# A change to a kernel

A Trainium2 kernel in raw Bass for eight cores. Each change is traced through the code before it is run; then its result is given, and at the end why.

## The inputs

From the reference program:

~~~python
D_MODEL = 1024
BATCH = 4
SEQ = 8192
DEPTH = 1
HEAD_DIM = D_MODEL // 16
N_ATTN_HEADS = 12
N_GMLP_GROUPS = 4
GMLP_DIM = HEAD_DIM
ATTN_WIDTH = N_ATTN_HEADS * HEAD_DIM
GMLP_WIDTH = N_GMLP_GROUPS * GMLP_DIM
MIX_WIDTH = ATTN_WIDTH + GMLP_WIDTH
IN_WIDTH = 3 * ATTN_WIDTH + 2 * GMLP_WIDTH
CHUNK = 128
BLOCK = 128
DILATED_PATTERNS = ((128, 1), (512, 4), (2048, 16))
D_FF = 4 * D_MODEL
EPS = 1e-6
def setup_inputs(seed: int = 0) -> dict:
    key = jax.random.key(seed)
    ks = jax.random.split(key, 16)
    f32 = jnp.float32
    nrm = lambda k, shape, scale: jax.random.normal(k, shape, f32) * scale
    G, C = N_GMLP_GROUPS, GMLP_DIM
    return {
        "x": nrm(ks[0], (BATCH, SEQ, D_MODEL), 1.0),
        "norm1_g": 1.0 + nrm(ks[1], (DEPTH, D_MODEL), 0.02),
        "w_in": nrm(ks[2], (DEPTH, D_MODEL, IN_WIDTH), D_MODEL ** -0.5),
        "sgu_ln_g": 1.0 + nrm(ks[3], (DEPTH, G, C), 0.02),
        "sgu_ln_b": nrm(ks[4], (DEPTH, G, C), 0.02),
        "sgu_w": nrm(ks[5], (DEPTH, G, CHUNK, CHUNK), CHUNK ** -0.5),
        "sgu_b": 1.0 + nrm(ks[6], (DEPTH, G, CHUNK), 0.02),
        "attn_out_g": 1.0 + nrm(ks[7], (DEPTH, ATTN_WIDTH), 0.02),
        "gmlp_out_g": 1.0 + nrm(ks[8], (DEPTH, GMLP_WIDTH), 0.02),
        "w_out": nrm(ks[9], (DEPTH, MIX_WIDTH, D_MODEL), MIX_WIDTH ** -0.5),
        "norm2_g": 1.0 + nrm(ks[10], (DEPTH, D_MODEL), 0.02),
        "w_ff1": nrm(ks[11], (DEPTH, D_MODEL, D_FF), D_MODEL ** -0.5),
        "w_ff2": nrm(ks[12], (DEPTH, D_FF, D_MODEL), D_FF ** -0.5),
        "final_norm_g": 1.0 + nrm(ks[13], (D_MODEL,), 0.02),
    }
~~~

## The kernel

This version passes the check below. Parts that the changes do not touch are left out, as marked.

~~~python
import math
import numpy as np
import concourse.bass as bass
import concourse.mybir as mybir
from concourse.bass_utils import run_bass_kernel_spmd
F32 = mybir.dt.float32
BF16 = mybir.dt.bfloat16
AF = mybir.ActivationFunctionType
ALU = mybir.AluOpType
AX = mybir.AxisListType
EPS = 1e-6
PATTERNS = (1, 4, 16)
# ... lines 13 to 44 left out
def ticks(keys, step=1):
    return {k: (i + 1) * step for i, k in enumerate(keys)}
def build_program():
    nc = bass.Bass("TRN2", target_bir_lowering=False)
    def din(name, shape):
        return nc.dram_tensor(name, shape, F32, kind="ExternalInput").ap()
# ... lines 51 to 58 left out
    w_ff1 = din("w_ff1", [8, 128, 8, 512])
    w_ff2 = din("w_ff2", [2, 8, 128, 4, 512])
# ... lines 61 to 72 left out
    w1s = nc.dram_tensor("w1s", [8, 128, 8, 512], BF16, kind="Internal").ap()
    w2s = nc.dram_tensor("w2s", [2, 8, 128, 4, 512], BF16, kind="Internal").ap()
# ... lines 75 to 205 left out
    ss_done, rs_done, xs_done, xtr_done = sem("ss_done"), sem("rs_done"), sem("xs_done"), sem("xtr_done")
    hnT_act, hnT_dve = sem("hnT_act"), sem("hnT_dve")
    wuz_in = sem("wuz_in")
    wk_in, wv_in = [sem("wk_in%d" % i) for i in range(6)], [sem("wv_in%d" % i) for i in range(2)]
    h_mm, h_act, h_dve = sem("h_mm"), sem("h_act"), sem("h_dve")
    khs_out = [sem("khs_out%d" % i) for i in range(2)]
    vrs_out = [sem("vrs_out%d" % i) for i in range(2)]
    wsT_done, rows_mm, rows_done, bb_done, ones1_done = sem("wsT_done"), sem("rows_mm"), sem("rows_done"), sem("bb_done"), sem("ones1_done")
    uz_mm, gelu_done = sem("uz_mm"), sem("gelu_done")
    zsq_done, msum_done, qsum_done, mean_done, m2_done = sem("zsq_done"), sem("msum_done"), sem("qsum_done"), sem("mean_done"), sem("m2_done")
    var_done, rsl_done, zsub_done, zn_done = sem("var_done"), sem("rsl_done"), sem("zsub_done"), sem("zn_done")
    mix_mm, lngm_done, addb_done = sem("mix_mm"), sem("lngm_done"), sem("addb_done")
    gmn_done, rg_done, gst_done = sem("gmn_done"), sem("rg_done"), sem("gst_done")
    gst_out = sem("gst_out")
    wqk_in = [sem("wqk_in%d" % i) for i in range(2)]
    wt_in = [sem("wt_in%d" % i) for i in range(2)]
    vones_done = sem("vones_done")
    w1s_out = [sem("w1s_out%d" % i) for i in range(8)]
    w2s_out = [sem("w2s_out%d" % i) for i in range(8)]
    kss_out = [sem("kss_out%d" % i) for i in range(2)]
    kh_in = [sem("kh_in%d" % i) for i in range(2)]
    v_in = [[sem("v_in%d_%d" % (i, j)) for j in range(5)] for i in range(2)]
    fill_mm, pj_done = sem("fill_mm"), sem("pj_done")
    qk_mm, exp_done, bias_done, pv_mm, acc_done = sem("qk_mm"), sem("exp_done"), sem("bias_done"), sem("pv_mm"), sem("acc_done")
    lnd_done, rec_done, attn_done = sem("lnd_done"), sem("rec_done"), sem("attn_done")
    att_out = sem("att_out")
    wof_in, wo_done = [sem("wof_in%d" % i) for i in range(2)], sem("wo_done")
    mixT_in = [sem("mixT_in%d" % i) for i in range(2)]
    g2_in, gf_in = sem("g2_in"), sem("gf_in")
    x_in = [sem("x_in%d" % i) for i in range(8)]
    sq_done, lnra_done, ra_done = sem("sq_done"), sem("lnra_done"), sem("ra_done")
    lnA_done, uz_done, lnv_done = sem("lnA_done"), sem("uz_done"), sem("lnv_done")
    lnrg_done, ln2_done, lnf_done = sem("lnrg_done"), sem("ln2_done"), sem("lnf_done")
    h1_done, ss2_done, r2_done, hn2_done, hn2T_done = sem("h1_done"), sem("ss2_done"), sem("r2_done"), sem("hn2_done"), sem("hn2T_done")
    W1_in = [sem("W1_in%d" % i) for i in range(NW1)]
    W2_in = [sem("W2_in%d" % i) for i in range(NW2)]
    ff1_mm, relu_done, aT_done, ff2_mm, h2_done = sem("ff1_mm"), sem("relu_done"), sem("aT_done"), sem("ff2_mm"), sem("h2_done")
    ssf_done, ssft_done, rf_done, ot_done = sem("ssf_done"), sem("ssft_done"), sem("rf_done"), sem("ot_done")
    out_sem = [sem("out_st%d" % i) for i in range(2)]
    def group(j):
        return j % 3, j // 3
    def x_dst(a):
        kind, r = group(a // 4)
        kb = r * 4 + a % 4
        if kind == 2:
            return hnTh[r % 2][:, :, a % 4 * 128:(a % 4 + 1) * 128]
        return (hnT0, hnT1)[kind][:, :, kb * 128:(kb + 1) * 128]
    def group_wait(eng, j):
        eng.wait_ge(hnT_act, 2 * j + 2)
# ... lines 255 to 265 stand in the diff
    def h_tiles(J):
        v = lambda j: [("v", j, r, half) for r in range(4) for half in range(2)]
        if 0 <= J - 1 < 12 and (J - 1) not in GG_IX:
            t = [("k", J - 1, m) for m in range(6)] + v(J - 1)
            return [t[0:4], t[4:7], t[7:11], t[11:14]]
        if J - 4 in GG_IX:
            return [v(J - 4)[2 * i:2 * i + 2] for i in range(4)]
        return [[], [], [], []]
    HT = [t for J in range(15) for ts in h_tiles(J) for t in ts]
    HT_IX = {k: i for i, k in enumerate(HT)}
    VG = [t[1] for t in HT if t[0] == "v" and t[2:] == (0, 0)]
    VG_IX = {j: i for i, j in enumerate(VG)}
    def h_left(eng, h):
        if h % 2 == 0:
            eng.wait_ge(h_act, h // 2 + 1)
        else:
            eng.wait_ge(h_dve, h // 2 + 1)
    def h_dst(eng, k, h):
        bank = 2 + h % 2
        if k[0] == "k":
            rnd, m = group(k[1])[1], k[2]
            if rnd >= 1:
                eng.wait_ge(khs_out[m // 3], 16 * rnd)
            return hst[m // 3][:, m % 3, :], ps[:, bank, :]
        g = VG_IX[k[1]]
        if g >= 2:
            eng.wait_ge(vrs_out[g % 2], 16 * (g // 2))
        return vst[g % 2][:, 3 * k[3]:3 * k[3] + 3, k[2], :], ps[:, bank, 0:384].rearrange("p (q c) -> p q c", c=128)
    UZ = []
    for J in range(16):
        if 0 <= J - 4 < 12 and (J - 4) in GG_IX:
            UZ.append(("gt", J - 4, 0))
        if 0 <= J - 1 < 12 and (J - 1) in GG_IX:
            UZ += [("uz", J - 1, i) for i in range(4)]
    UZ_IX = {k: i for i, k in enumerate(UZ)}
    UZ_N = ticks([k for k in UZ if k[0] == "uz"])
    def uz_left(eng, n):
        k = UZ[n]
        if k[0] == "uz":
            eng.wait_ge(uz_done, UZ_N[k])
        else:
            eng.wait_ge(gst_done, GG_IX[k[1]] + 1)
    SLOTS = [(P, k) for P in range(12) for k in range(24)]
    PJ = [(kk, t) for t in range(4) for kk in (1, 0)]
    NF = 8
    def prologue_items(T, q):
        items = []
        b, half = divmod(q, 2)
# ... lines 314 to 318 left out
    def slot_fill(P, k):
# ... lines 320 to 322 left out
        elif k % 3 == 0 and P < 11:
# ... lines 324 to 354 left out
    def fill_left(eng, k):
        if k[0] == "pj":
            eng.wait_ge(pj_done, PJ_N[k])
        elif k[0] == "sm":
            eng.wait_ge(lnra_done, k[1] + 1)
            eng.wait_ge(lnrg_done, k[1] + 1)
        elif k in H1_N:
            eng.wait_ge(h1_done, H1_N[k])
        elif k[0] == "th":
            eng.wait_ge(hn2T_done, TH_N[k])
        else:
            eng.wait_ge(relu_done, k[1] * 32 + k[2] + 1)
    def v_parts(Q):
        return 5 if PATTERNS[Q % 3] == 4 else 2
    V_IN = {(Q, i): 16 * len([R for R in range(Q % 2, Q + 1, 2) if i < v_parts(R)]) for Q in range(36) for i in range(v_parts(Q))}
    def w1_buf(n):
        return n % NW1
    W1_N = {n: 16 * (n // NW1 + 1) for n in range(64)}
    def f1_bank(f):
        return (4, 5, 0, 1, 2, 3)[f % 6]
    def f1_wait(eng, T, f):
        if (T, f) in F1_IX:
            eng.wait_ge(ff1_mm, F1_IX[(T, f)] + 1)
        else:
            eng.wait_ge(fill_mm, FILL_IX[("f1", T, f, 0)] + 1)
    def q_groups(d):
        if d == 1:
            return [[(0, 16 + 4 * g + j) for j in range(4)] for g in range(4)]
        if d == 4:
            return [[(r, 4 + j) for j in range(4)] for r in range(4)]
        return [[(4 * g + j, 1) for j in range(4)] for g in range(4)]
    def qk_tiles(d, u):
        (r, b), (r1, b1) = q_groups(d)[u // 2][2 * (u % 2):2 * (u % 2) + 2]
        if r1 == r:
            return [(r, b - 1, 0, b, 1), (r, b, 128, b, 2), (r, b1, 384, b1, 1)]
        return [(r, b - 1, 0, b, 1), (r, b, 128, b, 1), (r1, b1 - 1, 256, b1, 1), (r1, b1, 384, b1, 1)]
    def pv_tiles(d, u):
        (r, b), (r1, b1) = q_groups(d)[u // 2][2 * (u % 2):2 * (u % 2) + 2]
        if r1 == r:
            return [(r, b, 128, 0, 2, True, False), (r, b - 1, 0, 0, 1, False, True), (r, b1, 384, 1, 1, False, True)]
        return [(r, b - 1, 0, 0, 1, True, False), (r, b, 128, 0, 1, False, True),
                (r1, b1 - 1, 256, 1, 1, True, False), (r1, b1, 384, 1, 1, False, True)]
    def queries(t, d, r, b, n):
        if d == 1:
            return t[:, b * 128:(b + n) * 128]
        if d == 4:
            return t[:, b * 512:(b + n) * 512].rearrange("p (c r i) -> p r c i", r=4, i=8)[:, r, :, :]
        return t[:, :].rearrange("p (c r i) -> p r c i", r=16, i=8)[:, r, :, :]
# ... lines 403 to 408 stand in the diff
            kb = r * 4 + a % 4
            src = x_halo if kind == 2 else x_own
            row0 = kb * 128 + (2048 if kind == 1 else 0)
            if a >= 4:
                sp.wait_ge(ss_done, a - 3)
                sp.wait_ge(xs_done, a - 3)
            sp.dma_start(out=xt[a % 4][:], in_=src[row0:row0 + 128, :]).then_inc(xt_in[a % 4], 16)
        def store_k(rnd, i):
            for m in range(3 * i, 3 * i + 3):
                h_left(sp, HT_IX[("k", 3 * rnd + 2, m)])
            sp.dma_start(out=khs[:, rnd, 3 * i:3 * i + 3, :], in_=hst[i][:]).then_inc(khs_out[i], 16)
        def store_v(j):
            h_left(sp, HT_IX[("v", j, 3, 0)])
            h_left(sp, HT_IX[("v", j, 3, 1)])
            kind, r = group(j)
            row0 = r * 512 + (2048, 4096, 0)[kind]
            sp.dma_start(out=vrs[:, row0:row0 + 512, :].rearrange("q (n r) c -> n q (r c)", r=4),
                         in_=vst[VG_IX[j] % 2][:].rearrange("n q r c -> n q (r c)")).then_inc(vrs_out[VG_IX[j] % 2], 16)
        def store_gate(j):
            G = GG_IX[j]
            sp.wait_ge(gst_done, G + 1)
            sp.dma_start(out=mixs[row_tile(j), :, 6:8, :], in_=gst[:]).then_inc(gst_out, 16)
        sp.dma_start(out=g1bc[:], in_=g1_d).then_inc(g1_in, 16)
        for a in range(4):
            load_x_tile(a)
        for i, (dst, src) in enumerate(((wsf, ws_d), (tri, tri_d), (lng, lng_d), (lnb, lnb_d), (bsT, bs_d))):
            sp.dma_start(out=dst[:], in_=src).then_inc(gconst_in[i], 16)
        sp.dma_start(out=hm[:], in_=hmask_d).then_inc(hm_in, 16)
        sp.dma_start(out=gcol[:], in_=gcol_d).then_inc(gcol_in, 16)
        for J in range(16):
            for i in range(4):
                n = J * 4 + i
                if n + 4 < 48:
                    load_x_tile(n + 4)
                if i >= 2 and J in (3, 6, 9, 12):
                    store_k(J // 3 - 1, i - 2)
                if i == 0 and 1 <= J < 15:
                    j = J - 2 if J - 2 in VG_IX and J - 2 not in GG_IX else J - 5
                    if j in VG_IX:
                        store_v(j)
                if i == 2 and J - 4 in GG_IX:
                    store_gate(J - 4)
        def load_k(P):
            s, p = divmod(P, 6)
            if s == 0:
                src = khs[:, :, p, :]
            else:
                sp.wait_ge(kss_out[P % 2], 48)
                src = kss[p].rearrange("q (t n) -> q t n", n=512)
            sp.dma_start(out=kT[P % 2][:, 0:2048].rearrange("p (t n) -> p t n", n=512), in_=src).then_inc(kh_in[P % 2], 16)
        def load_v(Q):
# ... lines 460 to 469 left out
            elif d == 1:
# ... lines 471 to 481 left out
        def issue_w1(T, g):
            n = T * 8 + g
            if n < 8:
                sp.wait_ge(w1s_out[g], 16)
            if n >= NW1:
                f1_wait(sp, (n - NW1) // 8, (n - NW1) % 8 * 4 + 3)
            sp.dma_start(out=W1b[w1_buf(n)][:], in_=w1s[g]).then_inc(W1_in[w1_buf(n)], 16)
        def issue_w2(T, u):
            n = T * 16 + u
            h, g = units2[u]
            if n < 16:
                sp.wait_ge(w2s_out[g], 16 * (h + 1))
            if n >= NW2:
                sp.wait_ge(ff2_mm, (n - NW2 + 1) * 4)
            sp.dma_start(out=W2b[n % NW2][:], in_=w2s[h, g]).then_inc(W2_in[n % NW2], 16)
# ... lines 497 to 506 left out
        sp.wait_ge(ss_done, 48)
# ... lines 508 to 514 left out
        for P in range(12):
# ... lines 516 to 595 left out
        sp.wait_ge(out_sem[1], 256)
    def pool_program(gp):
        def z_center(j):
            G = GG_IX[j]
            zv = guz[group(j)[0]][:, :, 256:512].rearrange("p b (g c) -> p b g c", c=64)
            gp.wait_ge(mean_done, G + 1)
            gp.wait_ge(zsq_done, G + 1)
            gp.tensor_tensor(out=zv, in0=zv, in1=mean[:, G % 2, :].rearrange("p (b g) -> p b g", g=4).unsqueeze(3).broadcast_to([128, 4, 4, 64]),
                             op=ALU.subtract).then_inc(zsub_done, 1)
        def gate_shift(j):
            G = GG_IX[j]
            gp.wait_ge(lngm_done, G + 1)
            if G == 0:
                gp.wait_ge(bb_done, 4)
            gp.tensor_tensor(out=mb[:], in0=mb[:], in1=bb[:, :].unsqueeze(1).broadcast_to([128, 4, 256]), op=ALU.add).then_inc(addb_done, 1)
        def gate(j):
            G = GG_IX[j]
            gp.wait_ge(addb_done, G + 1)
            if G >= 1:
                gp.wait_ge(uz_mm, UZ_IX[("gt", GG[G - 1], 0)] + 1)
            gp.tensor_tensor(out=gmn[:], in0=mb[:], in1=guz[group(j)[0]][:, :, 0:256], op=ALU.mult).then_inc(gmn_done, 1)
        def load_weights(P):
            if P >= 2:
                gp.wait_ge(fill_mm, FILL_IX[("pj", P - 2, 0, 3)] + 1)
            gp.dma_start(out=wqk[P % 2][:], in_=w_qk[P % 6]).then_inc(wqk_in[P % 2], 16)
        def load_bias(P):
            if P >= 2:
                gp.wait_ge(bias_done, (P - 1) * 24)
            p = P % 6
            gp.dma_start(out=wt[P % 2][:], in_=wtab_d[:, 2 * p:2 * p + 2]).then_inc(wt_in[P % 2], 16)
        def square_attn(T):
            gp.wait_ge(mixT_in[T % 2], 16 * (T // 2 + 1))
            if T > 0:
                gp.wait_ge(fill_mm, FILL_IX[("sm", T - 1, 0, 0)] + 1)
            gp.tensor_tensor(out=sq[:], in0=mixT[T % 2][:], in1=mixT[T % 2][:], op=ALU.mult).then_inc(sq_done, 1)
        def square_relu(T, f):
            n = T * 32 + f
            if T > 0 and f == 0:
                gp.wait_ge(ff2_mm, T * 64)
            gp.wait_ge(relu_done, n + 1)
            gp.tensor_tensor(out=aT[:, f, :], in0=rl[n % 2][:], in1=rl[n % 2][:], op=ALU.mult).then_inc(aT_done, 1)
        gp.dma_start(out=ident[:], in_=ident_d).then_inc(ident_in, 16)
        gp.memset(ones1[:], 1.0).then_inc(ones1_done, 1)
        gp.wait_ge(ss_done, 1)
        gp.dma_start(out=wuz[:], in_=w_uz).then_inc(wuz_in, 16)
        for p in range(6):
            gp.wait_ge(ss_done, 5 + p)
            gp.dma_start(out=wk[:, p], in_=w_qk[p, :, 1]).then_inc(wk_in[p], 16)
# ... lines 644 to 661 stand in the diff
            gp.tensor_copy(out=v_ones(i, 0), in_=hm[:, :].unsqueeze(1).broadcast_to([128, 17, 64])).then_inc(vones_done, 1)
            gp.memset(v_ones(i, 1), 1.0).then_inc(vones_done, 1)
        gp.wait_ge(xs_done, 48)
        gp.wait_ge(ss_done, 48)
        load_bias(0)
        gp.wait_ge(hm_in, 16)
        mask_ones(0)
        for i in range(2):
            gp.wait_ge(khs_out[i], 64)
        load_bias(1)
        for i in range(2):
            gp.wait_ge(vrs_out[i], 96)
        mask_ones(1)
        for P in range(12):
            if 1 <= P < 11:
                load_weights(P + 1)
                load_bias(P + 1)
# ... lines 679 to 694 stand in the diff
            if P == 9:
                square_attn(0)
            if P == 11:
                square_attn(1)
        for T in range(8):
            for f in range(32):
                square_relu(T, f)
            if T + 2 < 8:
                square_attn(T + 2)
    def pe_program(pe):
        def transpose_x(a):
            pe.wait_ge(xs_done, a + 1)
            if a == 0:
                pe.wait_ge(ident_in, 16)
            if a >= 2:
                if a % 2 == 0:
                    pe.wait_ge(hnT_act, a // 2)
                else:
                    pe.wait_ge(hnT_dve, a // 2)
            for c in range(8):
                i = pe.transpose(psB[:, 6 + a % 2, c * 128:(c + 1) * 128], xs[a % 3][:, c * 128:(c + 1) * 128], ident[:])
            i.then_inc(xtr_done, 1)
        def row_sums():
            pe.wait_ge(wsT_done, 1)
            pe.wait_ge(ones1_done, 1)
            for g in range(4):
                m = pe.matmul(ps[:, 0, g:g + 1], lhsT=wsT[:, g, :], rhs=ones1[:], start=True, stop=True)
            m.then_inc(rows_mm, 1)
        def uz(j, i):
            kind, r = group(j)
            n = UZ_IX[("uz", j, i)]
            if i == 0:
                group_wait(pe, j)
                if n == 0:
                    pe.wait_ge(wuz_in, 16)
            if n >= 2:
                uz_left(pe, n - 2)
            src = (hnT0, hnT1)[kind]
            kb = r * 4 + i
            for c in range(8):
                m = pe.matmul(ps[:, 4 + n % 2, :], lhsT=src[:, c, kb * 128:(kb + 1) * 128], rhs=wuz[:, c, :], start=c == 0, stop=c == 7)
            m.then_inc(uz_mm, 1)
        def h_tile(k):
            h = HT_IX[k]
            j = k[1]
            kind, r = group(j)
            if k[0] == "k" and k[2] == 0:
                group_wait(pe, j)
# ... lines 743 to 757 left out
        def mix(j):
            G = GG_IX[j]
            pe.wait_ge(zn_done, G + 1)
            if G > 0:
                pe.wait_ge(lngm_done, G)
            else:
                pe.wait_ge(rows_done, 1)
            for b in range(2):
                for g in range(4):
                    m = pe.matmul(ps[:, b, :].rearrange("p (b c) -> p b c", c=256)[:, :, g * 64:(g + 1) * 64], lhsT=wsT[:, g, :],
                                  rhs=zn[:, 2 * b:2 * b + 2, g * 64:(g + 1) * 64], start=True, stop=True)
            m.then_inc(mix_mm, 1)
        def transpose_g(j):
            G = GG_IX[j]
# ... lines 772 to 779 left out
        def fill(k):
# ... lines 781 to 796 left out
            elif k[0] == "sm":
# ... lines 798 to 803 left out
            elif k[0] in ("oa", "og"):
# ... lines 805 to 813 left out
            elif k[0] == "th":
# ... lines 815 to 857 left out
        def pv(P, pi, u):
            d = PATTERNS[pi]
            U = unit_ix(P, pi, u)
            pe.wait_ge(bias_done, U + 1)
# ... lines 862 to 864 left out
                    pe.wait_ge(v_in[Q % 2][i], V_IN[(Q, i)])
                if P == 0 and pi < 2:
                    pe.wait_ge(vones_done, 2 * pi + 2)
                if P == 6 and pi < 2:
                    pe.wait_ge(vones_done, 5 + pi)
            if U < 2:
                uz_left(pe, len(UZ) - 1)
                uz_left(pe, len(UZ) - 2)
            if U >= 2:
                pe.wait_ge(acc_done, U - 1)
            vb = vaug[(P * 3 + pi) % 2]
            for hh in range(2):
                for r, kb, col, q, nq, first, last in pv_tiles(d, u):
                    o = q * 256 + hh * 128 if d == 16 else hh * 256 + q * 128
                    sec, x = v_place(d, r, kb)
                    x = x * 192 + 128 * (1 - hh)
                    m = pe.matmul(ps[:, 4 + U % 2, o:o + nq * 128], lhsT=vb[:, sec, x:x + 128],
                                  rhs=P2[U % 4][:, hh, col:col + 128 * nq], start=first, stop=last, skip_group_check=True)
            m.then_inc(pv_mm, 1)
        def ff1(T, f):
            if (T, f) in F1_MAIN[:6]:
                if f1_bank(f) in (4, 5):
                    pe.wait_ge(acc_done, 288)
                else:
                    pe.wait_ge(exp_done, 288)
            else:
                if f < 6 and f1_bank(f) < 4:
                    pe.wait_ge(h2_done, T * 8 - 4 + f1_bank(f) + 1)
                T0, f0 = F1_MAIN[F1_IX[(T, f)] - 6]
                pe.wait_ge(relu_done, T0 * 32 + f0 + 1)
            ff1_tile(T, f, f1_bank(f))
        def ff2(T, u):
            n = T * 16 + u
            h, g = units2[u]
            pe.wait_ge(W2_in[n % NW2], 16 * (n // NW2 + 1))
            if h == 0:
                pe.wait_ge(aT_done, T * 32 + (g + 1) * 4)
            for blk in range(4):
                if g == 0:
                    if h == 0:
                        pe.wait_ge(relu_done, T * 32 + 26 + blk + 1)
                    else:
                        pe.wait_ge(h2_done, T * 8 + blk + 1)
                for cc in range(4):
                    f = 4 * g + cc
                    m = pe.matmul(ps[:, blk, :], lhsT=aT[:, f, blk * 128:(blk + 1) * 128], rhs=W2b[n % NW2][:, cc, :],
                                  start=g == 0 and cc == 0, stop=g == 7 and cc == 3)
                m.then_inc(ff2_mm, 1)
# ... lines 913 to 924 stand in the diff
                    transpose_g(J - 4)
                if J - 1 in GG_IX:
                    uz(J - 1, i)
                for k in h_tiles(J)[i]:
                    h_tile(k)
        for k in PRE:
            fill(k)
        for u in range(3):
            qk(0, 0, u)
        for n, (P, k) in enumerate(SLOTS):
            if n + 3 < len(SLOTS):
                P1, k1 = SLOTS[n + 3]
                qk(P1, k1 // 8, k1 % 8)
            for it in slot_fill(P, k):
                fill(it)
            pv(P, k // 8, k % 8)
        for T in range(8):
            for f in range(NF if T == 0 else 0, 32):
                for it in mlp_fill(T, f):
                    fill(it)
                ff1(T, f)
            for u in range(16):
                ff2(T, u)
    def act_program(act):
        def norm_x(a):
            act.wait_ge(xt_in[a % 4], 16 * (a // 4 + 1))
            if a >= 1:
                act.wait_ge(ss_done, a)
            act.activation(out=junkx[:], in_=xt[a % 4][:], func=AF.Square, scale=1.0 / 32, accum_out=ssA[:, a:a + 1]).then_inc(ss_done, 1)
            act.wait_ge(ss_done, a + 1)
            act.activation(out=lnA[:, a:a + 1], in_=ssA[:, a:a + 1], func=AF.Ln, bias=EPS).then_inc(lnA_done, 1)
            act.wait_ge(lnA_done, a + 1)
            act.activation(out=rsA[:, a:a + 1], in_=lnA[:, a:a + 1], func=AF.Exp, scale=-0.5).then_inc(rs_done, 1)
        def evac_x(a):
            act.wait_ge(xtr_done, a + 1)
            act.copy(out=x_dst(a), in_=psB[:, 6 + a % 2, :].rearrange("p (c i) -> p c i", i=128)).then_inc(hnT_act, 1)
        def gelu(j):
            act.wait_ge(uz_done, 4 * GG_IX[j] + 4)
            gu = guz[group(j)[0]]
            act.activation(out=gu[:], in_=gu[:], func=AF.Gelu_apprx_tanh).then_inc(gelu_done, 1)
        def evac_h(k):
            h = HT_IX[k]
            act.wait_ge(h_mm, h + 1)
            dst, src = h_dst(act, k, h)
            act.copy(out=dst, in_=src).then_inc(h_act, 1)
        def z_square(j):
            G = GG_IX[j]
            act.wait_ge(gelu_done, G + 1)
            if G >= 1:
                act.wait_ge(qsum_done, G)
            act.activation(out=sqb[:], in_=guz[group(j)[0]][:, :, 256:512], func=AF.Square).then_inc(zsq_done, 1)
        def z_rs(j):
            G = GG_IX[j]
            c = G % 2
            act.wait_ge(var_done, G + 1)
            act.activation(out=lnv[:, c, :], in_=var[:, c, :], func=AF.Ln, bias=EPS).then_inc(lnv_done, 1)
            act.wait_ge(lnv_done, G + 1)
            act.activation(out=rsl[:, c, :], in_=lnv[:, c, :], func=AF.Exp, scale=-0.5).then_inc(rsl_done, 1)
        def evac_fill(k):
# ... lines 984 to 999 left out
            elif k[0] == "sm":
# ... lines 1001 to 1008 left out
            elif k[0] == "f1":
# ... lines 1010 to 1023 left out
            act.activation(out=den, in_=den, func=AF.Ln).then_inc(lnd_done, 1)
            act.wait_ge(lnd_done, n + 1)
            if n >= 2:
                act.wait_ge(attn_done, n - 1)
            act.activation(out=rec[nps, :], in_=den, func=AF.Exp, scale=-1.0).then_inc(rec_done, 1)
        def fold_gain(i):
            act.wait_ge(wof_in[i % 2], 16 * (i // 2 + 1))
            if i == 0:
                act.wait_ge(gcol_in, 16)
            act.activation(out=wo[:, i, :], in_=wof[i % 2][:], func=AF.Copy, scale=gcol[:, i:i + 1]).then_inc(wo_done, 1)
        def norm_h(T, b):
            n = T * 4 + b
            act.wait_ge(h1_done, H1_N[("og", T, b, 1)])
            if n >= 2:
                act.wait_ge(fill_mm, FILL_IX[("th", (n - 2) // 4, (n - 2) % 4, 0)] + 1)
            act.activation(out=hn2[b % 2][:], in_=h1[T % 2][:, b, :], func=AF.Square, scale=1.0 / 32, accum_out=ss2[:, n:n + 1]).then_inc(ss2_done, 1)
            act.wait_ge(ss2_done, n + 1)
            act.activation(out=lnt[:, 1, n:n + 1], in_=ss2[:, n:n + 1], func=AF.Ln, bias=EPS).then_inc(ln2_done, 1)
            act.wait_ge(ln2_done, n + 1)
            act.activation(out=r2[:, n:n + 1], in_=lnt[:, 1, n:n + 1], func=AF.Exp, scale=-0.5).then_inc(r2_done, 1)
        def norms_at(items):
            for k in items:
                if k[0] == "oa" and k[2] > 0 and k[3] == 0:
                    norm_h(k[1], k[2] - 1)
                if k[0] == "th" and k[2] == 2:
                    norm_h(k[1], 3)
        def relu(T, f, bk):
            n = T * 32 + f
            if (T, f) in F1_IX:
                act.wait_ge(ff1_mm, F1_IX[(T, f)] + 1)
            else:
                act.wait_ge(fill_mm, FILL_IX[("f1", T, f, 0)] + 1)
            if n >= 2:
                act.wait_ge(aT_done, n - 1)
            act.activation(out=rl[n % 2][:], in_=ps[:, bk, :], func=AF.Relu).then_inc(relu_done, 1)
        def final_sq(T, h, blk):
            n = T * 4 + blk
            act.wait_ge(h2_done, T * 8 + h * 4 + blk + 1)
            act.wait_ge(ssf_done, T * 8 + h * 4 + blk)
            act.activation(out=junkc[:], in_=h1[T % 2][:, blk, h * 512:(h + 1) * 512], func=AF.Square, scale=1.0 / 32,
                           accum_out=ssf[:, n, h:h + 1]).then_inc(ssf_done, 1)
        def final_rs(T, blk):
            n = T * 4 + blk
            act.wait_ge(ssft_done, n + 1)
            act.activation(out=lnt[:, 2, n:n + 1], in_=ssft[:, n:n + 1], func=AF.Ln, bias=EPS).then_inc(lnf_done, 1)
            act.wait_ge(lnf_done, n + 1)
            act.activation(out=rf[:, n:n + 1], in_=lnt[:, 2, n:n + 1], func=AF.Exp, scale=-0.5).then_inc(rf_done, 1)
        norm_x(0)
# ... lines 1072 to 1094 stand in the diff
        for k in PRE:
            evac_fill(k)
        for u in range(3):
            exp(0, 0, u)
        for n, (P, k) in enumerate(SLOTS):
            if n + 3 < len(SLOTS):
                P1, k1 = SLOTS[n + 3]
                exp(P1, k1 // 8, k1 % 8)
            items = slot_fill(P, k)
            for it in items:
                evac_fill(it)
            norms_at(items)
            if (P, k) in RECIP_AT:
                recip(P - 1, RECIP_AT[(P, k)] // 2, RECIP_AT[(P, k)] % 2)
            if P == 8 and k >= 8 and k % 2 == 0:
                fold_gain(k // 2 - 4)
        for T in range(8):
            for f in range(NF if T == 0 else 0, 32):
                items = mlp_fill(T, f)
                for it in items:
                    evac_fill(it)
                norms_at(items)
                relu(T, f, f1_bank(f))
                if T == 0 and f < NF + 4:
                    recip(11, f - NF, 0)
                    recip(11, f - NF, 1)
            for h in range(2):
                for blk in range(4):
                    final_sq(T, h, blk)
            for blk in range(4):
                final_rs(T, blk)
    def dve_program(v):
        def scale_x(a):
            if a == 0:
                v.wait_ge(g1_in, 16)
            v.wait_ge(rs_done, a + 1)
            if a >= 3:
                v.wait_ge(xtr_done, a - 2)
            v.scalar_tensor_tensor(out=xs[a % 3][:], in0=xt[a % 4][:], scalar=rsA[:, a:a + 1], in1=g1bc[:], op0=ALU.mult, op1=ALU.mult).then_inc(xs_done, 1)
        def evac_x(a):
            v.wait_ge(xtr_done, a + 1)
            v.tensor_copy(out=x_dst(a), in_=psB[:, 6 + a % 2, :].rearrange("p (c i) -> p c i", i=128)).then_inc(hnT_dve, 1)
        def evac_h(k):
            h = HT_IX[k]
            v.wait_ge(h_mm, h + 1)
            dst, src = h_dst(v, k, h)
            v.tensor_copy(out=dst, in_=src).then_inc(h_dve, 1)
        def evac_uz(j, i):
            G = GG_IX[j]
# ... lines 1144 to 1161 left out
        def z_stats(j):
            G = GG_IX[j]
            c = G % 2
            zv = guz[group(j)[0]][:, :, 256:512].rearrange("p b (g c) -> p b g c", c=64)
            v.wait_ge(gelu_done, G + 1)
            v.tensor_reduce(out=msum[:, c, :].rearrange("p (b g) -> p b g", g=4), in_=zv, axis=AX.X, op=ALU.add).then_inc(msum_done, 1)
            v.wait_ge(msum_done, G + 1)
            v.tensor_scalar(out=mean[:, c, :], in0=msum[:, c, :], scalar1=1.0 / 64, scalar2=None, op0=ALU.mult).then_inc(mean_done, 1)
            v.wait_ge(zsq_done, G + 1)
            v.tensor_reduce(out=qsum[:, c, :], in_=sqb[:].rearrange("p b (g c) -> p (b g) c", c=64), axis=AX.X, op=ALU.add).then_inc(qsum_done, 1)
            v.wait_ge(mean_done, G + 1)
            v.tensor_tensor(out=m2[:, c, :], in0=mean[:, c, :], in1=mean[:, c, :], op=ALU.mult).then_inc(m2_done, 1)
            v.wait_ge(m2_done, G + 1)
            v.wait_ge(qsum_done, G + 1)
            v.scalar_tensor_tensor(out=var[:, c, :], in0=qsum[:, c, :], scalar=1.0 / 64, in1=m2[:, c, :], op0=ALU.mult, op1=ALU.subtract).then_inc(var_done, 1)
        def z_scale(j):
            G = GG_IX[j]
            zv = guz[group(j)[0]][:, :, 256:512].rearrange("p b (g c) -> p b g c", c=64)
            v.wait_ge(zsub_done, G + 1)
            v.wait_ge(rsl_done, G + 1)
            if G >= 1:
                v.wait_ge(mix_mm, G)
            v.tensor_tensor(out=zn[:].rearrange("p b (g c) -> p b g c", c=64), in0=zv,
                            in1=rsl[:, G % 2, :].rearrange("p (b g) -> p b g", g=4).unsqueeze(3).broadcast_to([128, 4, 4, 64]), op=ALU.mult).then_inc(zn_done, 1)
        def mix_gain(j):
            G = GG_IX[j]
            v.wait_ge(mix_mm, G + 1)
            if G == 0:
                v.wait_ge(gconst_in[2], 16)
            else:
                v.wait_ge(gmn_done, G)
            v.tensor_tensor(out=mb[:], in0=ps[:, 0:2, :].rearrange("p k (b c) -> p (k b) c", c=256),
                            in1=lng[:, :].unsqueeze(1).broadcast_to([128, 4, 256]), op=ALU.mult).then_inc(lngm_done, 1)
        def evac_gate(j):
            G = GG_IX[j]
# ... lines 1197 to 1202 left out
        def evac_fill(k):
# ... lines 1204 to 1219 left out
            elif k[0] == "th":
# ... lines 1221 to 1235 left out
        def bias(P, pi, u):
# ... lines 1237 to 1242 left out
            v.tensor_tensor(out=pv4, in0=pv4, in1=wt[wb][:, :, pi, :].unsqueeze(2).broadcast_to([128, 2, 2, 256]), op=ALU.mult).then_inc(bias_done, 1)
        def accumulate(P, pi, u):
# ... lines 1245 to 1253 left out
            q = 2 * half
            if d == 1:
                dst = acc[P % 2][:, :, (4 * gi + q) * 128:(4 * gi + q + 2) * 128]
                src = ps[:, 4 + U % 2, :].rearrange("p (h n) -> p h n", h=2)
            elif d == 4:
                dst = acc[P % 2][:, :, q * 512:(q + 2) * 512].rearrange("p h (c r i) -> p h r c i", r=4, i=8)[:, :, gi, :, :]
                src = ps[:, 4 + U % 2, :].rearrange("p (h c i) -> p h c i", h=2, i=8)
            else:
                dst = acc[P % 2][:].rearrange("p h (c r i) -> p r (h c) i", r=16, i=8)[:, 4 * gi + q:4 * gi + q + 2, :, :]
                src = ps[:, 4 + U % 2, :].rearrange("p (q c i) -> p q c i", q=2, i=8)
            if pi == 0:
                v.tensor_copy(out=dst, in_=src).then_inc(acc_done, 1)
            else:
                v.tensor_tensor(out=dst, in0=dst, in1=src, op=ALU.add).then_inc(acc_done, 1)
        def scale_attn(P, ch, hh):
            if ch == 0 and hh == 0 and P >= 1:
                v.wait_ge(att_out, 16 * P)
            nps = slice(0, 64) if hh == 0 else slice(64, 128)
            v.wait_ge(rec_done, P * 8 + ch * 2 + hh + 1)
            v.tensor_tensor(out=att[nps, ch * 512:(ch + 1) * 512],
                            in0=acc[P % 2][nps, hh, ch * 512:(ch + 1) * 512], in1=rec[nps, :], op=ALU.mult).then_inc(attn_done, 1)
        def add_h2(T, h, blk):
            v.wait_ge(ff2_mm, T * 64 + h * 32 + 28 + blk + 1)
            hsl = h1[T % 2][:, blk, h * 512:(h + 1) * 512]
            v.tensor_tensor(out=hsl, in0=hsl, in1=ps[:, blk, :], op=ALU.add).then_inc(h2_done, 1)
        def final(T, blk):
            n = T * 4 + blk
            v.wait_ge(ssf_done, T * 8 + 4 + blk + 1)
            v.tensor_tensor(out=ssft[:, n:n + 1], in0=ssf[:, n, 0:1], in1=ssf[:, n, 1:2], op=ALU.add).then_inc(ssft_done, 1)
            if n == 0:
                v.wait_ge(gf_in, 16)
            if n >= 2:
                v.wait_ge(out_sem[n % 2], 16 * (n // 2))
            v.wait_ge(rf_done, n + 1)
            v.scalar_tensor_tensor(out=ot[n % 2][:], in0=h1[T % 2][:, blk, :], scalar=rf[:, n:n + 1], in1=gfbc[:], op0=ALU.mult, op1=ALU.mult).then_inc(ot_done, 1)
        scale_x(0)
        scale_x(1)
        for J in range(15):
            for i in range(4):
                n = J * 4 + i
                if n + 2 < 48:
                    scale_x(n + 2)
                if n < 48 and n % 2 == 1:
                    evac_x(n)
                if J - 1 in GG_IX:
                    evac_uz(J - 1, i)
                for k in h_tiles(J)[i]:
                    if HT_IX[k] % 2 == 1:
# ... lines 1302 to 1322 stand in the diff
            if n + 2 < len(SLOTS):
                P1, k1 = SLOTS[n + 2]
                bias(P1, k1 // 8, k1 % 8)
            items = slot_fill(P, k)
            for it in items:
                evac_fill(it)
            scales_at(items)
            if (P, k) in SCALE_AT:
                scale_attn(P - 1, SCALE_AT[(P, k)] // 2, SCALE_AT[(P, k)] % 2)
            accumulate(P, k // 8, k % 8)
        for T in range(8):
            for f in range(NF if T == 0 else 0, 32):
                items = mlp_fill(T, f)
                for it in items:
                    evac_fill(it)
                scales_at(items)
                if T == 0 and f < NF + 4:
                    scale_attn(11, f - NF, 0)
                    scale_attn(11, f - NF, 1)
                if T > 0 and f % 2 == 1 and f < 8:
                    final(T - 1, f // 2)
            for h in range(2):
                for blk in range(4):
                    add_h2(T, h, blk)
        for blk in range(4):
            final(7, blk)
    sp_program(nc.sync)
    pool_program(nc.gpsimd)
    pe_program(nc.tensor)
    act_program(nc.scalar)
    dve_program(nc.vector)
    return nc
_CACHE = {}
def _host_consts():
    if "c" not in _CACHE:
        _CACHE["c"] = dict(
            wtab=make_wtab(),
            tri=np.triu(np.ones((128, 128), dtype=np.float32)),
            ident=np.eye(128, dtype=np.float32),
        )
    return _CACHE["c"]
def kernel(x, norm1_g, w_in, sgu_ln_g, sgu_ln_b, sgu_w, sgu_b, attn_out_g, gmlp_out_g,
           w_out, norm2_g, w_ff1, w_ff2, final_norm_g):
    f = lambda a: np.ascontiguousarray(np.asarray(a, dtype=np.float32))
    x = f(x)
    consts = _host_consts()
    bc = lambda v, n: np.ascontiguousarray(np.broadcast_to(f(v).reshape(1, n), (128, n)))
    shared = dict(
# ... lines 1371 to 1374 left out
        w_ff1=np.ascontiguousarray(f(w_ff1)[0].reshape(8, 128, 8, 512).transpose(2, 1, 0, 3)),
        w_ff2=np.ascontiguousarray(f(w_ff2)[0].reshape(8, 4, 128, 2, 512).transpose(3, 0, 2, 1, 4)),
# ... lines 1377 to 1405 left out
~~~

## The check

Each version is built for the chip and then run in the instruction-level simulator with its race detector on. The run must end, and the outputs must be finite and agree with the reference within bounds. A version can fail by a data race, a semaphore race, a deadlock, NaN or inf, wrong values, a read of memory that it has not written, or a refusal by the build. The simulator fills memory that was never written with NaN and refuses most reads of bytes that still belong to an earlier tile.

## Change 1, to the kernel above

~~~diff
--- before.py
+++ after.py
@@ -255,11 +255,8 @@
         eng.wait_ge(hnT_dve, 2 * j + 2)
     GG = [j for j in range(12) if group(j)[0] < 2]
     GG_IX = {j: i for i, j in enumerate(GG)}
-    def gate_step(J):
-        if J >= 3 and J % 3 < 2:
-            j = J // 3 * 3 - 3
-            return J % 3, j, j + 1
-        return None, None, None
+    def gated(J):
+        return J - 2 if J - 2 in GG_IX else None
     def row_tile(j):
         kind, r = group(j)
         return kind * 4 + r
@@ -403,6 +400,7 @@
     def unit_ix(P, pi, u):
         return P * 24 + pi * 8 + u
     units2 = [(h, g) for h in range(2) for g in range(8)]
+    CASTS = [[2 * P, 2 * P + 1] for P in range(5)] + [[5 + P] for P in range(5, 11)] + [[]]
     def sp_program(sp):
         def load_x_tile(a):
             kind, r = group(a // 4)
@@ -644,18 +642,17 @@
         for i in range(2):
             gp.wait_ge(ss_done, 11 + 2 * i)
             gp.dma_start(out=wv[:, i], in_=w_v[i]).then_inc(wv_in[i], 16)
-        for J in range(3, 14):
-            step, ja, jb = gate_step(J)
+        for J in range(2, 13):
+            j = gated(J)
             if J in (8, 10):
                 load_weights(J // 2 - 4)
-            if step == 0:
-                z_center(ja)
-                z_center(jb)
-                gate_shift(ja)
-                gate(ja)
-            elif step == 1:
-                gate_shift(jb)
-                gate(jb)
+            if 4 <= J < 12:
+                gp.wait_ge(ss_done, 4 * J)
+                gp.dma_start(out=w1s[J - 4], in_=w_ff1[J - 4]).then_inc(w1s_out[J - 4], 16)
+            if j is not None:
+                z_center(j)
+                gate_shift(j)
+                gate(j)
         def v_ones(i, sec):
             return vaug[i][:, sec, :].rearrange("p (k m) -> p k m", m=64)[:, 0:49:3, :]
         def mask_ones(i):
@@ -679,16 +676,12 @@
             if P == 6:
                 gp.wait_ge(pv_mm, 144)
                 gp.memset(v_ones(1, 0), 1.0).then_inc(vones_done, 1)
-            if P < 8:
-                for i in range(3 * P, 3 * P + 3):
-                    gp.wait_ge(bias_done, P * 24 + 10 + 5 * (i % 3))
-                    if i < 8:
-                        gp.dma_start(out=w1s[i], in_=w_ff1[i]).then_inc(w1s_out[i], 16)
-                    else:
-                        h, g = units2[i - 8]
-                        if h == 1:
-                            gp.wait_ge(w2s_out[g], 16)
-                        gp.dma_start(out=w2s[h, g], in_=w_ff2[h, g]).then_inc(w2s_out[g], 16)
+            for i in CASTS[P]:
+                gp.wait_ge(bias_done, P * 24 + 14 + 5 * (i - CASTS[P][0]))
+                h, g = units2[i]
+                if h == 1:
+                    gp.wait_ge(w2s_out[g], 16)
+                gp.dma_start(out=w2s[h, g], in_=w_ff2[h, g]).then_inc(w2s_out[g], 16)
             if P == 5:
                 gp.wait_ge(pv_mm, 136)
                 gp.memset(v_ones(0, 0), 1.0).then_inc(vones_done, 1)
@@ -913,12 +906,9 @@
         for J in range(15):
             if J == 2:
                 row_sums()
-            step, ja, jb = gate_step(J)
-            if step == 1:
-                mix(jb)
             for i in range(4):
-                if step == 0 and i == 2:
-                    mix(ja)
+                if i == 3 and gated(J) is not None:
+                    mix(gated(J))
                 if J < 12:
                     transpose_x(J * 4 + i)
                 if i == 0 and J - 4 in GG_IX:
@@ -1072,23 +1062,19 @@
         norm_x(1)
         norm_x(2)
         for J in range(15):
-            step, ja, jb = gate_step(J)
+            j = gated(J)
             for i in range(4):
                 n = J * 4 + i
-                if step == 0 and i == 0:
-                    gelu(ja)
-                    gelu(jb)
+                if j is not None and i == 0:
+                    gelu(j)
                 if n + 3 < 48:
                     norm_x(n + 3)
                 if n < 48 and n % 2 == 0:
                     evac_x(n)
-                if step == 0 and i == 0:
-                    z_square(ja)
-                if step == 0 and i == 1:
-                    z_rs(ja)
-                    z_square(jb)
-                if step == 0 and i == 2:
-                    z_rs(jb)
+                if j is not None and i == 0:
+                    z_square(j)
+                if j is not None and i == 1:
+                    z_rs(j)
                 for k in h_tiles(J)[i]:
                     if HT_IX[k] % 2 == 0:
                         evac_h(k)
@@ -1302,21 +1288,17 @@
                         evac_h(k)
                 if J == 1 and i == 0:
                     causal_weights()
-                if J == 2 and i == 3:
+                if J == 2 and i == 1:
                     shift_row()
-                step, ja, jb = gate_step(J)
+                j = gated(J)
                 if i == 0 and J - 4 in GG_IX:
                     evac_gate(J - 4)
-                if step == 0 and i == 0:
-                    z_stats(ja)
-                if step == 0 and i == 1:
-                    z_scale(ja)
-                    z_stats(jb)
-                if step == 0 and i == 2:
-                    mix_gain(ja)
-                    z_scale(jb)
-                if step == 1 and i == 0:
-                    mix_gain(jb)
+                if j is not None and i == 0:
+                    z_stats(j)
+                if j is not None and i == 2:
+                    z_scale(j)
+                if j is not None and i == 3:
+                    mix_gain(j)
         bias(0, 0, 0)
         bias(0, 0, 1)
         for n, (P, k) in enumerate(SLOTS):
~~~

### Trace

**Step 1. The diff in order.**
- `gate_step` becomes `gated(J)`, which gives J-2 when that is in GG. GG = 0,1,3,4,6,7,9,10, so J = 2,3,5,6,8,9,11,12.
- `CASTS` is a 12-entry list of w_ff2 unit numbers for each P.
- Pool, load phase: J runs 2..12, with one group per J. The w_ff1 casts move here for J = 4..11 (`w1s`, `w1s_out`, wait on `ss_done`).
- Pool, attention phase: only w_ff2 casts remain (`w2s`, `w2s_out`, wait on `bias_done`).
- PE: `mix` at i == 3 (PSUM banks 0 and 1, `zn`).
- ACT: `gelu`, `z_square`, `z_rs`, one group per J (`guz`, `sqb`, `lnv`, `rsl`).
- DVE: `shift_row` moves from i = 3 to i = 1 of J = 2; `z_stats`, `z_scale`, `mix_gain` sit at i = 0, 2, 3.

**Step 2. Names and coverage.** Each of the eight groups is visited once in GG order on Pool, PE, ACT and DVE. Pool's range(2,13) includes J = 12 (j = 10), so every G-based count still reaches 8. No printed use of `gate_step`, `step`, `ja` or `jb` remains.

**Step 3. First trip, J = 2, G = 0: can it deadlock?** ACT `gelu(0)` waits `uz_done` 4, met by DVE's `evac_uz(0,3)` at J = 1. `z_square(0)` follows norm_x(11) and evac_x(8); the latter needs `transpose_x(8)`, which needs xs_done 9, given at DVE n = 7. DVE `z_stats(0)` then gets gelu_done 1 and zsq_done 1. ACT `z_rs(0)` at i = 1 waits var_done 1.

Pool must reach `z_center(0)`, but the wv loads ahead of it wait `ss_done` up to 13. That tick is norm_x(12), issued by ACT at n = 9 just before `z_rs(0)`. Its x tile needs ss_done 9 and xs_done 9, already given. So zsub_done 1 arrives and DVE's `z_scale(0)` at i = 2 proceeds.

PE `mix(0)` at i = 3 waits zn_done 1. DVE's i = 2 work needs only PE work of i ≤ 2, issued before `mix`. DVE's `evac_x(11)` needs the transpose after `mix`, which does not depend on `mix_gain`. There is no cycle.

**Step 4. Is `shift_row` in time?** PE issues `row_sums()` at the start of J = 2, after `wsT_done` from J = 1. DVE calls `shift_row` at i = 1; `mix(0)` waits `rows_done` 1 and `gate_shift(0)` waits `bb_done` 4. The DVE calls that need those results come later, at i = 3. The body of `shift_row` is left out. The printed order gives it rows before it and consumers behind waits.

**Step 5. The Pool chain in the middle and at the end.** `gate(j)` waits for the previous group's gate transpose on PE, which stays at J = j+4. `gate(1)` at Pool J = 3 waits gt(0), at PE J = 4; PE gets past J = 3 because `z_center(1)` precedes that gate. `z_center(3)`, needed by DVE at J = 5 i = 2, follows gate(1) and the J = 5 cast.

`gate(3)` needs gt(1) at J = 5, before its group-4 successor at J = 6. `gate(4)` needs gt(3) at J = 7, before `z_center(6)` at J = 8. `gate(9)` needs gt(7) at J = 11, before J = 12. `gate(10)` needs gt(9) at J = 13, and gt(10) comes at J = 14. Each wait points to a PE step that does not need the blocked Pool work. `mix_gain(3)` at J = 5 waits gmn_done 2, met after gt(0).

**Step 6. Does a cast wait stall `z_center`?** The cast at J waits `ss_done` 4J, which is norm_x(4J-1), issued by ACT at n = 4J-4, the start of J-1. For J = 5 that is 20; for J = 11 it is 44. Both come before ACT's own blocking `z_rs` of that J.

**Step 7. Buffers that now turn over sooner.**
- `zn`: `z_scale` waits `mix_mm` G.
- Banks 0 and 1: `mix` waits `lngm_done` G, the DVE read.
- `mb`: `mix_gain` waits `gmn_done` G.
- `gmn`: the uz_mm wait on the previous gt.
- `sqb`: `qsum_done` G.
- The two-deep `mean`: G overwrites G-2, whose Pool reader was waited on through `zsub_done` in `z_scale(G-2)`.
- `var` and `lnv`: rsl_done, waited by the same `z_scale`, closes ACT's earlier reads.
- `rsl`: its reader `z_scale(G-2)` finished before `mix_mm` G-1, which `mix_gain(G-2)` waited on before `var` of G; ACT waits that var_done.

`z_center` writes over z in place: mean_done follows the wait on msum_done and zsq_done closes ACT's read.

**Step 8. `guz` reuse.** The next group of the same kind is evacuated at J = j+4, and `gate(j)` is now called earlier than before. The wait in `evac_uz` stands in left-out lines. If it waits for gate(j), step 5 shows that this is reachable: gate(1) needs gt(0) at J = 4, and guz[1] is rewritten at J = 5.

**Step 9. w1s.** J-4 runs 0..7, each with its own semaphore, one increment of 16. `issue_w1` waits `w1s_out[g]` 16 for n < 8. The cast is issued from Pool, which the Trainium skill names as the only path for a casting DMA.

**Step 10. w2s.** CASTS has 5 + 6 + 1 = 12 entries covering units 0..15. The thresholds are P*24 + 14, and +19 for a second unit, both inside P. For h == 1 the Pool waits `w2s_out[g]` 16 before issuing, so 16 and 32 cannot be met by a mixture of increments, and `issue_w2` waits 16*(h+1). At P = 5, unit 10 waits 134, then the memset waits pv_mm 136; both are below the end of P = 5.

**Step 11. Later casts: can they block?** Units 13..15 now wait bias_done 206, 230 and 254, at P = 8, 9, 10. Loads for P+1 are issued ahead of the cast in each P, so the next pair's weights and bias are safe.

At P = 9, `square_attn(0)` now sits behind 230, the bias of slot k = 13. PE runs qk three slots ahead and DVE bias two, so a `sm` fill at P = 9 before about k = 11 would deadlock. The slots in `slot_fill` are left out. `fold_gain` finishes `wo` only at P = 8, k = 22, which fits output projection fills of P ≥ 9 without placing `sm`.

Likewise SP's place for `issue_w2` is left out; a prefetch of an h = 1 unit ahead of a needed load would stall. No printed line shows either.

**Step 12. Forecast.** The gating pipeline closes on explicit waits. The riskiest new access is `mix(0)` writing banks 0 and 1 in the same J as `row_sums`; `pe.wait_ge(rows_done, 1)` closes it. The remaining risk is a deadlock from the later casts against unseen fills or prefetches. A pass is the more likely result.

Verdict before the run: it passes the check (chance of passing: 77 in 100).

### Result

The version passed the check. It also gave the right result on a Trainium2 chip.

## Why change 1 passed

A near version deadlocked:

~~~text
DeadlockException: Deadlock detected!
simulate(): machine quiescent with 5 timeline(s) still parked — deadlock:
  Core 0: DVE waits for PE, PE waits for DVE.
  Core 0: DVE is stuck at I-19283 (EventSemaphore, just before kernel.py:1122): xtr_done (Sem116) is 11 and must be >= 12. PE I-2084 (Matmult, kernel.py:708) would add 1, but comes 18 instructions after I-2066, where PE is stuck; 36 more instructions would add to it.
  Core 0: PE is stuck at I-2066 (EventSemaphore, just before kernel.py:760): rows_done (Sem137) is 0 and must be >= 1. DVE I-19288 (TensorCopy, kernel.py:1141) would add 1, but comes 5 instructions after I-19283, where DVE is stuck.
[cut]
~~~

From that version to this one:

~~~diff
--- before.py
+++ after.py
@@ -1289,5 +1289,5 @@
                 if J == 1 and i == 0:
                     causal_weights()
-                if J == 2 and i == 3:
+                if J == 2 and i == 1:
                     shift_row()
                 j = gated(J)
~~~

`mix` for group 0 moved from J == 3 to J == 2, i == 3. On PE it is issued there before `transpose_x(J * 4 + i)` for tile 11. For G == 0 it waits `pe.wait_ge(rows_done, 1)`, and `shift_row` on DVE gives that count. On DVE at i == 3, `evac_x(11)` comes first and waits `xtr_done` 12, which only `transpose_x(11)` gives.

The line that keeps this right is `if J == 2 and i == 1:`. It puts `shift_row()` after `evac_x(9)`, whose `xtr_done` 10 comes from a transpose that PE issues before `mix(0)`.

The near version called `shift_row()` at i == 3. Its message shows the cycle: DVE is stuck on `xtr_done`, 11 of 12, with the `rows_done` TensorCopy 5 instructions later. PE is stuck on `rows_done`, 0 of 1, with the increment to `xtr_done` 18 instructions later. The old kernel could keep i == 3 because its first `mix` came at J == 3.

The deciding rule comes from the code and the message: an engine held at a wait issues nothing behind it, so two engines must not each hold the other's increment behind their own wait.

The trace in hindsight. The forecast was right. Steps 3 and 4 decided it, but incompletely. Step 3 puts `mix` before the transpose of tile 11 yet tests the cycle only against `zn_done` and `mix_gain`. Step 4 finds `rows_done` in time without saying that i == 3 would put it behind `evac_x(11)`. Step 12 names the right wait, for the banks.

False: step 3, "xs_done 9, given at DVE n = 7"; `scale_x(n + 2)` gives it at n = 6.

Steps 4, 8 and 11 rested on left-out lines. The message shows that a DVE TensorCopy would raise `rows_done`. The pass settles, for the simulator, the `guz` reuse and the feared stalls from `sm` fills and w_ff2 prefetches; the chip run gave the right result.

To carry over. When a consumer with a one-time wait moves earlier on one engine, find its producer on the other engine. Check that no wait ahead of the producer needs an instruction queued behind the moved consumer.
